# A change to a kernel

A Trainium2 kernel in raw Bass. Each change is traced through the code before it is run; then its result is given, and at the end why.

## The inputs

From the reference program:

~~~python
D_MODEL = 1024
BATCH = 1
SEQ = 512
DEPTH = 2
N_MIXERS = 2
EPS = 1e-6
SSM_EXPAND = 2
SSM_D_INNER = SSM_EXPAND * D_MODEL
SSM_HEAD_DIM = 64
SSM_HEADS = SSM_D_INNER // SSM_HEAD_DIM
SSM_GROUPS = 8
SSM_HEADS_PER_GROUP = SSM_HEADS // SSM_GROUPS
SSM_STATE = 128
SSM_CONV = 4
SSM_CHUNK = 128
SSM_BC_DIM = SSM_GROUPS * SSM_STATE
SSM_CONV_DIM = SSM_D_INNER + 2 * SSM_BC_DIM
SSM_IN_DIM = SSM_D_INNER + SSM_CONV_DIM + SSM_HEADS
ATT_HEAD_DIM = 64
ATT_Q_HEADS = D_MODEL // ATT_HEAD_DIM
ATT_KV_HEADS = 4
ATT_GQA = ATT_Q_HEADS // ATT_KV_HEADS
ATT_WIDTH = ATT_Q_HEADS * ATT_HEAD_DIM
ATT_KV_WIDTH = ATT_KV_HEADS * ATT_HEAD_DIM
ATT_IN_DIM = 2 * ATT_WIDTH + 2 * ATT_KV_WIDTH
WINDOW = 128
ATT_BLOCK = 128
ROPE_THETA = 500000.0
ROPE_DIM = ATT_HEAD_DIM // 4
N_SSM_LAYERS = (DEPTH + 1) // 2
N_ATT_LAYERS = DEPTH // 2
DEPTH_2 = 1
GDN_HEADS = 4
GDN_HEAD_DIM = 128
MLSTM_HEADS = 4
MLSTM_HEAD_DIM = 128
GDN_W = GDN_HEADS * GDN_HEAD_DIM
CONV_WIDTH = 4
GDN_CHUNK = 64
def setup_inputs(seed=0):
    out = dict(first_inputs(seed))
    for name, value in second_inputs(seed + 1).items():
        if name != "x":
            out[name + "_2"] = value
    return out
def setup_inputs(seed=0):
    import zlib
    import numpy as np
    out = dict(_drawn_inputs(seed))
    spreads = {}
    factors = {'att_sinks': 7.412,
     'norm_mix_w_2': 8.0,
     'gdn_norm_w_2': 22.122,
     'mlstm_i_bias_2': 41.374,
     'mlstm_norm_w_2': 64.0,
     'norm_xa_w_2': 22.646,
     'norm_mem_w_2': 22.414,
     'norm_ffn_w_2': 64.0,
     'peer_u_2': 2.676,
     'norm_final_w_2': 32.342}
    for name, (base, spread) in spreads.items():
        noise = np.random.default_rng([zlib.crc32(name.encode()), seed]).standard_normal(out[name].shape)
        drawn = base * np.exp(spread * noise) if base else spread * noise
        out[name] = __import__('jax').numpy.asarray(drawn.astype(out[name].dtype))
    for name, factor in factors.items():
        out[name] = (out[name] * factor).astype(out[name].dtype)
    return out
~~~

## The kernel

This version passes the check below. Parts that the changes do not touch are left out, as marked.

~~~python
from contextlib import ExitStack
import concourse.bass as bass
from concourse import mybir
F32 = mybir.dt.float32
F32R = mybir.dt.float32r
U32 = mybir.dt.uint32
I32 = mybir.dt.int32
ALU = mybir.AluOpType
ACT = mybir.ActivationFunctionType
AX = mybir.AxisListType
P = 128
SEQ = 512
TT = SEQ // P
D = 1024
DT = D // P
# ... lines 16 to 19 left out
DI = 2048
# ... lines 21 to 24 left out
XS_T, BC_T = DI // P, GROUPS * STATE // P
CM_T = XS_T + 2 * BC_T
# ... lines 27 to 40 left out
        self.eng, self.sem, self.n, self.turn = eng, sem, start, None
# ... lines 42 to 51 left out
        self.turn, self.n = (i, per, self.n), 0
# ... lines 53 to 55 left out
        self.turn, self.n = None, base + count * per
class Machine:
# ... lines 58 to 63 left out
        self.banks = [ctx.enter_context(nc.psum_tensor(f"bank{i}", [P, 512], F32)) for i in range(8)]
# ... lines 65 to 81 left out
        self.after = sb("after", [P, P])
# ... lines 83 to 95 left out
    def open_parts(self, scope):
        self.parts = scope.enter_context(self.nc.sbuf_tensor(f"w_parts_{self.unit}", [P, 2, 2, UNIT], F32R))
    def at(self, kb, name, shape, dtype=F32):
        return self.nc.alloc_sbuf_tensor_at(name, shape, dtype, offset=self.floor + int(kb * 1024))
    def place_parts(self):
        self.parts = self.at(PARTS_AT, f"w_parts_{self.unit}", [P, 2, 2, UNIT], F32R)
# ... lines 102 to 105 left out
    def row(self, name, width):
        return self.row_at(self.ins["row_at"][name], width)
    def row_at(self, at, width):
        r = self.ins["rows"]
        return bass.AP(tensor=r.tensor, offset=r.offset + at, ap=[[0, P], [1, width]])
# ... lines 111 to 130 left out
def split_weights(m, pool, n):
    u0 = m.split
    m.split += n
    zeros = m.zero[:, :].broadcast_to([P, UNIT])
    def four(i, first, fresh):
        for s in range(RING):
            pool.wait_ge(m.w_loaded[s], i * 16 + 16 * (first // RING + 1))
            pool.sem_inc(m.w_held, 1)
            if s >= 2 or not fresh:
                pool.wait_ge(m.w_used, i * RING + (first + s - 1))
                pool.sem_inc(m.w_held, 1)
            high, low = (m.parts[:, s % 2, x, :] for x in range(2))
            pool.tensor_tensor(high, m.ring[:, s, :], zeros, ALU.add).then_inc(m.w_high, 1)
            pool.wait_ge(m.w_high, i * RING + (first + s + 1))
            pool.sem_inc(m.w_held, 1)
            pool.tensor_tensor(low, m.ring[:, s, :], high, ALU.subtract).then_inc(m.w_split, 1)
    if u0 == 0:
        four(0, 0, True)
        u0, n = RING, n - RING
    with pool.Fori(0, n // RING) as i:
        four(i, u0, False)
def split_ahead(m, pool, n, parts=None, pause=None):
    for u in range(m.split, m.split + n):
        high, low = ((m.parts if parts is None else parts)[:, u % 2, x, :] for x in range(2))
        pool.wait_ge(m.w_loaded[u % RING], 16 * (u // RING + 1))
        if parts is None:
            pool.wait_ge(m.w_used, u - 1)
        pool.tensor_tensor(high, m.ring[:, u % RING, :], m.zero[:, :].broadcast_to([P, UNIT]), ALU.add).then_inc(m.w_high, 1)
        pool.wait_ge(m.w_high, u + 1)
        if pause is not None and u == m.split:
            pool.wait_ge(*pause)
        pool.tensor_tensor(low, m.ring[:, u % RING, :], high, ALU.subtract).then_inc(m.w_split, 1)
    m.split += n
PASSES = ((0, 0), (0, 1), (1, 0))
def columns_out(m, pe, n, rhs, width, free, free0, banks):
    u0 = m.unit
    m.unit += n
    with pe.Fori(0, n // RING) as i:
        for s in range(RING):
            pe.wait_ge(m.w_split, i * RING + (u0 + s + 1))
            pe.wait_ge(free, i * RING + (free0 + s))
            mm = column(m, pe, s, rhs, banks[s][:, 0:width])
            mm.then_inc(m.w_used, 1)
def column(m, pe, s, rhs, out, ready=None):
    for k in range(DT):
        if ready is not None:
            pe.wait_ge(ready, k + 1)
# ... lines 178 to 181 left out
def nothing(c, at):
    pass
def tokens_out(m, pe, chunks, kt, lhs, tiles, done, before_bank, bank_of, ready=None, after=nothing):
    for c in range(chunks):
        for kk in range(kt // 2):
            u = m.unit
            m.unit += 1
            pe.wait_ge(m.w_split, u + 1)
            if ready is not None and c == 0:
                pe.wait_ge(ready, 2 * kk + 2)
            for t in range(tiles):
                if kk == 0:
                    before_bank(c, t)
                for k in (2 * kk, 2 * kk + 1):
                    for a, b in PASSES:
                        mm = pe.matmul(bank_of(c, t)[:, :], lhs[a][:, k, t * P:(t + 1) * P],
                                       m.parts[:, u % 2, b, (k % 2) * 512:(k % 2 + 1) * 512],
                                       start=(k == 0 and (a, b) == PASSES[0]),
                                       stop=(k == kt - 1 and (a, b) == PASSES[-1]), skip_group_check=True)
                if kk == kt // 2 - 1:
                    if t < tiles - 1:
                        mm.then_inc(done, 1)
            mm.then_inc(m.w_used, 1)
            after(c, kk)
def wait_tokens(m, eng, u0, kt, tiles, done, c, t):
    if t < tiles - 1:
        eng.wait_ge(done, (tiles - 1) * c + t + 1)
    else:
        eng.wait_ge(m.w_used, u0 + (c + 1) * kt // 2)
class NormTurn:
    def __init__(self, m, c, name, src, turned, gain, tiles, width, banks, kb, kb_diag):
        self.m, self.src, self.turned = m, src, turned
        self.gain, self.tiles, self.width, self.banks = gain, tiles, width, banks
        self.diag = m.at(kb_diag, name + "_diag", [P, tiles, P])
        self.stat = m.at(kb_diag + 2, name + "_stat", [P, 3, tiles])
        self.squares = m.at(kb, name + "_squares", [P, tiles, width])
# ... lines 218 to 224 left out
    def vector(self, dve, step):
# ... lines 226 to 231 left out
        step(dve.tensor_scalar(st[:, 1, :], st[:, 0, :], 1.0 / self.width, EPS, ALU.mult, ALU.add))
# ... lines 233 to 240 left out
    def tensor(self, pe, ks):
        pe.wait_ge(self.diag_ready, self.tiles)
        for k in ks:
            if k >= len(self.banks):
                pe.wait_ge(self.turned_ready, k - len(self.banks) + 1)
            for t in range(self.tiles):
                mm = pe.matmul(self.banks[k % len(self.banks)][:, t * P:(t + 1) * P], self.src[:, t, k * P:(k + 1) * P],
                               self.diag[:, t, :], start=True, stop=True)
            mm.then_inc(self.turned_in_bank, 1)
    def scalar_turned(self, act):
        for k in range(self.width // P):
# ... lines 252 to 254 left out
    def vector_turned(self, dve):
        for k in range(self.width // P):
# ... lines 257 to 259 left out
class RootMean:
    def __init__(self, m, c, name, kb, pieces):
# ... lines 262 to 264 left out
        self.squared, self.mean_ready, self.ready = (m.sem(c, name + x) for x in ("_squared", "_mean", "_ready"))
# ... lines 266 to 280 left out
    def scalar(self, act):
        act.wait_ge(self.mean_ready, 1)
        act.activation(self.stat[:, 0, :], self.stat[:, 2, :], ACT.Sqrt).then_inc(self.ready, 1)
        act.wait_ge(self.ready, 1)
class RowOf:
    def __init__(self, m, c, name, kb, rms, bank):
        self.m, self.rms, self.bank = m, rms, bank
        self.diag = m.at(kb, name + "_diag", [P, TT, P])
        self.row = m.at(kb + 2, name + "_row", [P, SEQ])
        self.diag_ready, self.done = m.sem(c, name + "_diag"), m.sem(c, name + "_done")
    def vector_diag(self, dve):
        dve.wait_ge(self.rms.ready, 1)
        for t in range(TT):
            dve.tensor_scalar(self.diag[:, t, :], self.m.ident[:, :], self.rms.of(t), None, ALU.mult).then_inc(self.diag_ready, 1)
    def tensor(self, pe):
        pe.wait_ge(self.diag_ready, TT)
        for t in range(TT):
            mm = pe.matmul(self.bank[:, t * P:(t + 1) * P], self.m.ones[:, :], self.diag[:, t, :], start=True, stop=True)
        mm.then_inc(self.done, 1)
    def vector(self, dve, step):
        dve.wait_ge(self.done, 1)
        step(dve.tensor_copy(self.row[:, :], self.bank[:, :]))
class Turn:
    def __init__(self, m, c, name, src, h, gain, bank):
        self.m, self.src, self.h, self.gain, self.bank = m, src, h, gain, bank
        self.in_bank, self.high_ready, self.ready = (m.sem(c, name + x) for x in ("_in_bank", "_high", "_ready"))
    def tensor(self, pe, k, t):
        mm = pe.transpose(self.bank(k)[:, t * P:(t + 1) * P], self.src[:, t, k * P:(k + 1) * P], self.m.ident[:, :])
        if t == TT - 1:
            mm.then_inc(self.in_bank, 1)
    def scalar(self, act, k):
        act.wait_ge(self.in_bank, k + 1)
        act.activation(self.h[0][:, k, :], self.bank(k)[:, :], ACT.Copy, scale=self.gain(k)).then_inc(self.high_ready, 1)
    def vector(self, dve, k):
        dve.wait_ge(self.high_ready, k + 1)
# ... lines 316 to 321 stand in the diff
        self.out_done, self.added = m.sem(c, name + "_out_done"), m.sem(c, name + "_added")
        self.u0 = m.unit
        self.turn = Turn(m, c, name + "_turn", m.resid, h, gain, self.turn_bank)
    def bank_of(self, ch, t):
        return self.m.banks[(UPPER, LOWER)[ch] + t]
    def wait(self, eng, ch, t):
        wait_tokens(self.m, eng, self.u0, self.kt, TT, self.out_done, ch, t)
class PlainOut(Out):
    def __init__(self, m, c, name, kt, lhs, lhs_ready, h, gain, rms, junk):
        super().__init__(m, c, name, kt, lhs, lhs_ready, h, gain)
        self.rms, self.junk = rms, junk
    def turn_bank(self, k):
        return self.m.banks[UPPER + k % 4]
    def tensor(self, pe, before_bank=nothing, beside=nothing):
        def after(ch, kk):
            beside(ch, kk)
            if ch == 1 and kk < 2:
                pe.wait_ge(self.added, TT)
                for k in (2 * kk, 2 * kk + 1):
                    for t in range(TT):
                        self.turn.tensor(pe, k, t)
        tokens_out(self.m, pe, 2, self.kt, self.lhs, TT, self.out_done, before_bank, self.bank_of, self.lhs_ready, after)
        for t in range(TT):
            pe.wait_ge(self.added, TT + t + 1)
            for k in range(4, DT):
                if t == 0:
                    pe.wait_ge(self.turn.ready, k - 3)
                self.turn.tensor(pe, k, t)
    def vector(self, dve, step):
        for ch in range(2):
            for t in range(TT):
                self.wait(dve, ch, t)
                here = self.m.resid[:, t, ch * 512:(ch + 1) * 512]
                dve.tensor_tensor(here, here, self.bank_of(ch, t)[:, :], ALU.add).then_inc(self.added, 1)
# ... lines 356 to 373 left out
class NormedOut(Out):
    def __init__(self, m, c, name, kt, lhs, lhs_ready, h, gain, rms, y, junk, kb, post, extra=None):
        super().__init__(m, c, name, kt, lhs, lhs_ready, h, gain)
        self.rms, self.y, self.junk, self.extra = rms, y, junk, extra
# ... lines 378 to 381 left out
        self.gain_loaded, self.squared, self.mean_ready, self.rstd_ready = (m.sem(c, name + x) for x in
                                                                            ("_gain_loaded", "_squared", "_mean", "_rstd"))
    def turn_bank(self, k):
# ... lines 385 to 392 stand in the diff
                self.turn.tensor(pe, k, t)
    def vector(self, dve, step):
        st, y = self.stat, self.y
        dve.wait_ge(self.gain_loaded, 16)
        for ch in range(2):
            for t in range(TT):
                here = slice(ch * 512, (ch + 1) * 512)
                dve.wait_ge(self.squared, TT * ch + t + 1)
                last = dve.tensor_tensor(y[:, t, here], self.bank_of(ch, t)[:, :], self.gain_row[:, here], ALU.mult)
# ... lines 402 to 415 left out
    def scalar(self, act):
        for ch in range(2):
            for t in range(TT):
                self.wait(act, ch, t)
                act.activation(self.junk[:, t, ch * 512:(ch + 1) * 512], self.bank_of(ch, t)[:, :], ACT.Square,
# ... lines 421 to 452 left out
def mamba(m, mem_h):
    nc = m.nc
    with ExitStack() as c:
# ... lines 456 to 459 left out
        with ExitStack() as c2:
            conved = c2.enter_context(nc.sbuf_tensor("ssm_conved", [P, CM_T, SEQ], F32))
# ... lines 462 to 467 left out
def convolve(m, dve, step, tiles, u1, taps, bias, row, acc, silu_done, conv_done):
    tap_at = m.ins["col_at"][taps]
    dve.sem_inc(conv_done, 4)
    with dve.Fori(0, tiles // 4) as i:
        step.loop(i, 16)
        for b in range(4):
# ... lines 474 to 476 left out
            step(dve.tensor_tensor(bank, bank, row, ALU.mult))
# ... lines 478 to 483 left out
            for late in (1, 2):
                step(dve.scalar_tensor_tensor(half[:, late:], bank[:, 0:SEQ - late], tap(3 - late),
                                              half[:, late:], ALU.mult, ALU.add))
            dve.scalar_tensor_tensor(half[:, 3:], bank[:, 0:SEQ - 3], tap(0), half[:, 3:],
                                     ALU.mult, ALU.add).then_inc(conv_done, 1)
        step.end_loop(tiles // 4)
def silu_convolved(act, tiles, conved, acc, silu_done, conv_done):
    act.sem_inc(silu_done, 2)
    with act.Fori(0, tiles // 2) as i:
        for b in range(2):
            act.wait_ge(conv_done, i * 2 + (4 + b + 1))
# ... lines 495 to 500 left out
class SmallOut:
    def __init__(self, m, c, name, width, banks, kb):
        self.m, self.width, self.banks = m, width, banks
        self.w = m.at(kb, name + "_w", [P, DT, width])
        self.parts = m.at(kb + 1, name + "_w_parts", [P, 2, DT, width], F32R)
        self.narrow = m.at(kb + 3, name + "_narrow", [P, SEQ])
        self.loaded, self.split, self.done, self.copied = (m.sem(c, f"{name}_{n}") for n in
                                                           ("loaded", "split", "done", "copied"))
    def tensor(self, pe, h):
        wide, turned = self.banks
        pe.wait_ge(self.split, 2)
        for k in range(DT):
            for a, b in PASSES:
                mm = pe.matmul(wide[0:self.width, :], self.parts[:, a, k, :], h[b][:, k, :],
                               start=(k == 0 and (a, b) == PASSES[0]), stop=(k == DT - 1 and (a, b) == PASSES[-1]))
        mm.then_inc(self.done, 1)
        pe.wait_ge(self.copied, 1)
        for t in range(TT):
            mm = pe.transpose(turned[:, t * self.width:(t + 1) * self.width], self.narrow[0:self.width, t * P:(t + 1) * P],
                              self.m.ident[0:self.width, 0:self.width])
        mm.then_inc(self.done, 1)
    def scalar(self, act, dst, rms):
        act.wait_ge(self.done, 1)
        act.activation(self.narrow[0:self.width, :], self.banks[0][0:self.width, :], ACT.Copy).then_inc(self.copied, 1)
        act.wait_ge(self.done, 2)
        for t in range(TT):
            act.activation(dst[:, t, :], self.banks[1][:, t * self.width:(t + 1) * self.width], ACT.Copy, scale=rms.of(t))
def mamba_in(m, z_gate, conved, dt_raw, rows):
    nc, ins = m.nc, m.ins
    ZC = DI // 512
    with ExitStack() as c:
        sem = lambda n: m.sem(c, n)
        h = [m.at(H_AT + 16 * x, f"ssm_h_{y}", [P, DT, SEQ], F32R) for x, y in enumerate(("high", "low"))]
        m.place_parts()
# ... lines 535 to 541 stand in the diff
        junk = conved[:, 0:2 * TT, :].rearrange("p (t a) n -> p t (a n)", t=TT)
        u0 = m.unit
        u1 = u0 + 4 * ZC
        block = c.enter_context(nc.Block())
        @block.sync
        def _(sp):
# ... lines 548 to 553 left out
            for n, name in enumerate(("ssm_dt_bias", "ssm_a_log", "ssm_d")):
                sp.dma_start(rows[:, n, :], m.row(name, HEADS)).then_inc(rows_loaded, 16)
            stream_weights(m, sp, 4 * ZC + CM_T)
            sp.wait_ge(rows_loaded, 48)
        @block.gpsimd
        def _(pool):
            split_weights(m, pool, 4 * ZC + CM_T)
            split_small(pool, raw.w, raw.parts, raw.loaded, raw.split)
        @block.tensor
        def _(pe):
            for k in range(DT):
                if k % 2 == 0:
                    pe.wait_ge(m.x_loaded[k // 2], 16)
                if k >= 4:
                    pe.wait_ge(turn.ready, k - 3)
                for t in range(TT):
                    turn.tensor(pe, k, t)
            def before_bank(ch, t):
                if ch == 1 and t == 0:
# ... lines 573 to 582 stand in the diff
            step = m.steps(dve, m.dve_step)
            for k in range(DT):
                turn.vector(dve, k)
            rms.vector(dve, step)
            row.vector_diag(dve)
            row.vector(dve, step)
            convolve(m, dve, step, CM_T, u1, "ssm_conv_w", "ssm_conv_b", row.row[:, :], acc, silu_done, conv_done)
            m.keep(step)
        @block.scalar
        def _(act):
# ... lines 593 to 598 left out
            for ch in range(ZC):
                for t in range(TT):
                    wait_tokens(m, act, u0, DT, TT, z_done, ch, t)
                    act.activation(z_gate[:, t, ch * 512:(ch + 1) * 512], m.banks[4 * (ch % 2) + t][:, :],
                                   ACT.Silu, scale=rms.of(t)).then_inc(z_read, 1)
            silu_convolved(act, CM_T, conved, acc, silu_done, conv_done)
            raw.scalar(act, dt_raw, rms)
def mamba_scan(m, z_gate, conved, dt_raw, rows, xs):
    nc = m.nc
    GW = HPG * HD
    with ExitStack() as c:
# ... lines 610 to 619 left out
        with ExitStack() as cb:
# ... lines 621 to 632 left out
            bank_of = lambda j: turn_banks[j % len(turn_banks)]
# ... lines 634 to 637 left out
            def _(pe):
                for j in range(N_TURN):
# ... lines 640 to 642 left out
                    for t in range(TT):
                        mm = pe.transpose(bank_of(j)[:, t * P:(t + 1) * P], conved[:, j, t * P:(t + 1) * P], m.ident[:, :])
# ... lines 645 to 650 left out
            def _(dve):
                step = m.steps(dve, m.dve_step)
                def copies(first, last):
                    for j in range(first, last):
                        if dve_takes(j):
                            dve.wait_ge(turned, j + 1)
                            dve.tensor_copy(place(j), bank_of(j)[:, :].rearrange("p (t n) -> p t n", t=TT)).then_inc(by_dve, 1)
# ... lines 658 to 672 left out
            def _(act):
                step = m.steps(act, m.act_step)
                def copies(first, last):
                    for j in range(first, last):
                        if not dve_takes(j):
                            act.wait_ge(turned, j + 1)
                            act.activation(place(j), bank_of(j)[:, :].rearrange("p (t n) -> p t n", t=TT), ACT.Copy)\
# ... lines 680 to 828 left out
def mamba_out_attention_in(m, z_gate, mem_h):
    nc, ins = m.nc, m.ins
    qk, v, gate = (m.at(33, "att_qk", [P, TT, QW + KVW]), m.at(53, "att_v", [P, TT, KVW]), m.at(57, "att_gate", [P, TT, QW]))
    with ExitStack() as c:
        turned = [m.at(33 + 32 * x, f"ssm_y_{y}", [P, XS_T, SEQ], F32R) for x, y in enumerate(("high", "low"))]
        squares = m.at(H_AT, "ssm_gate_squares", [P, TT, DI])
        h = [m.at(H_AT + 16 * x, f"att_h_{y}", [P, DT, SEQ], F32R) for x, y in enumerate(("high", "low"))]
        m.place_parts()
        kt = XS_T
        sums, extra = m.at(97, "ssm_gate_sums", [P, TT]), m.at(97.0625, "ssm_gate_extra", [P, TT])
        summed = m.sem(c, "ssm_gate_summed")
        gturn = Turn(m, c, "ssm_gturn", z_gate, turned, lambda k: m.col("ssm_gate_norm", k), lambda k: m.banks[LOWER + k % 4])
        rms = RootMean(m, c, "att_norm", 97.25, 1)
        out = NormedOut(m, c, "ssm_o", kt, turned, gturn.ready, h, lambda k: m.col("pre_norm1", k), rms, z_gate[:, :, 0:D],
                        z_gate[:, :, D:], 98, "post_norm0", extra[:, :])
        project = AttentionIn(m, c, qk, v, gate, h, out.turn.ready, rms, m.unit + kt)
        mem = m.at(0, "xa_mem", [P, MT, D])
        mem_loaded = m.sem(c, "xa_mem_loaded")
        norm_m = NormTurn(m, c, "xa_mnorm", mem, mem_h, lambda k: m.col("norm_mem", k), MT, D, m.banks[LOWER:LOWER + 4], 24, 114)
        block = c.enter_context(nc.Block())
        @block.sync
        def _(sp):
            out.sync(sp)
            stream_weights(m, sp, kt)
            project.sync(sp)
        @block.gpsimd
        def _(pool):
            split_weights(m, pool, kt)
            split_ahead(m, pool, RING, pause=(out.added, TT))
# ... lines 858 to 869 stand in the diff
            step = m.steps(dve, m.dve_step)
            for k in range(kt):
                gturn.vector(dve, k)
# ... lines 873 to 881 left out
        def _(act):
            for k in range(kt):
                gturn.scalar(act, k)
# ... lines 885 to 895 left out
class PlainTurn:
    def __init__(self, m, c, name, src, turned, tiles, width, banks, gain=None):
        self.gain = gain
        self.m, self.src, self.turned, self.tiles, self.width, self.banks = m, src, turned, tiles, width, banks
# ... lines 900 to 902 left out
    def vector(self, dve, step):
        pass
    def scalar_sums(self, act):
# ... lines 906 to 913 stand in the diff
                mm = pe.transpose(self.banks[k % len(self.banks)][:, t * P:(t + 1) * P], self.src[:, t, k * P:(k + 1) * P],
                                  self.m.ident[:, :])
            mm.then_inc(self.turned_in_bank, 1)
    def scalar_turned(self, act):
        for k in range(self.width // P):
# ... lines 919 to 922 left out
    def vector_turned(self, dve):
        for k in range(self.width // P):
# ... lines 925 to 932 left out
def attention(m, qk, v, gate, mem_h):
    nc = m.nc
    turned = m.at(73, "att_turned", [P, (QW + KVW) // P, SEQ])
    attention_core(m, qk, v, gate, turned, mem_h)
    m.clear_signals()
class AttentionIn:
    CH = 5
    def __init__(self, m, c, qk, v, gate, h, h_ready, rms, u0):
        sem = lambda n: m.sem(c, n)
        self.m, self.qk, self.v, self.gate, self.h, self.h_ready, self.rms, self.u0 = m, qk, v, gate, h, h_ready, rms, u0
        self.units = self.CH * DT // 2
# ... lines 944 to 948 left out
        self.done, self.read, self.pos_loaded, self.sin_ready, self.ang_ready = (
            sem("att_in_done"), sem("att_in_read"), sem("att_pos_loaded"), sem("att_sin_ready"), sem("att_ang_ready"))
    def bank_of(self, ch, t):
        return self.m.banks[(UPPER, LOWER)[ch % 2] + t]
# ... lines 953 to 955 left out
    def tensor(self, pe, norm_m):
        def before_bank(ch, t):
            if ch == 0:
                pe.wait_ge(self.h_ready, max(2, t + 1))
            if ch >= 2:
                pe.wait_ge(self.read, TT * (ch - 2) + t + 1)
        def memory(ch, kk):
            if ch == self.CH - 1 and kk in (1, 2):
                pe.wait_ge(self.read, TT * (self.CH - 1))
                norm_m.tensor(pe, range(4 * kk - 4, 4 * kk))
        tokens_out(self.m, pe, self.CH, DT, self.h, TT, self.done, before_bank, self.bank_of, self.h_ready, memory)
    def scalar(self, act, norm_m):
# ... lines 968 to 970 left out
        for ch in range(self.CH):
            if ch == self.CH - 1:
                norm_m.scalar_turned(act)
            for t in range(TT):
                wait_tokens(self.m, act, self.u0, DT, TT, self.done, ch, t)
                bank, rstd = self.bank_of(ch, t), self.rms.of(t)
                if ch < 2:
                    act.activation(qk[:, t, ch * 512:(ch + 1) * 512], bank[:, :], ACT.Copy, scale=rstd).then_inc(self.read, 1)
                elif ch == 2:
                    act.activation(qk[:, t, QW:QW + KVW], bank[:, 0:KVW], ACT.Copy, scale=rstd)
                    act.activation(v[:, t, :], bank[:, KVW:2 * KVW], ACT.Copy, scale=rstd).then_inc(self.read, 1)
                else:
                    act.activation(gate[:, t, (ch - 3) * 512:(ch - 2) * 512], bank[:, :], ACT.Silu, scale=rstd)\
                       .then_inc(self.read, 1)
    def vector(self, dve, step):
# ... lines 986 to 1008 left out
        dve.wait_ge(self.read, 3 * TT)
# ... lines 1010 to 1021 left out
def attention_core(m, qk, v, gate, turned, mem_h):
# ... lines 1023 to 1025 left out
    with ExitStack() as c:
# ... lines 1027 to 1043 left out
        m.place_parts()
# ... lines 1045 to 1055 left out
        def _(sp):
            sp.dma_start(sinks[:, :], m.row("att_sinks", QH)).then_inc(sink_loaded, 16)
# ... lines 1058 to 1064 left out
        def _(pool):
            pool.memset(mask[:, :], 0.0).then_inc(mask_made, 1)
            pool.wait_ge(mask_made, 1)
            pool.affine_select(out=mask[:, 0:P], in_=mask[:, 0:P], compare_op=ALU.is_gt, fill=1e30, base=0,
                               pattern=[[1, P]], channel_multiplier=-1)
# ... lines 1070 to 1075 stand in the diff
                n, jj = units[u]
                if u >= 2:
                    pe.wait_ge(scores_read, u - 1)
                lo = lo_of(n)
# ... lines 1080 to 1190 left out
        def _(act):
# ... lines 1192 to 1203 left out
            for u in range(N):
# ... lines 1205 to 1218 left out
                if u in turn_after:
                    half, t = turn_after[u]
                    act.wait_ge(side_turned, 2 * half + t + 1)
# ... lines 1222 to 1228 stand in the diff
    nc = m.nc
    with ExitStack() as c:
        sb = lambda n, s, d=F32: c.enter_context(nc.sbuf_tensor(n, s, d))
        conved = sb("hyb_conved", [P, HC_T, SEQ])
# ... lines 1233 to 1247 left out
def attention_out_hybrid_in(m, qk, att_gate, conved, gate, v_one, small, rows):
    nc, ins = m.nc, m.ins
    with ExitStack() as c:
        sem = lambda n: m.sem(c, n)
        parts = [m.at(73 + 16 * x, f"att_turned_{y}", [P, DT, SEQ], F32R) for x, y in enumerate(("high", "low"))]
        h = [m.at(H_AT + 16 * x, f"hyb_h_{y}", [P, DT, SEQ], F32R) for x, y in enumerate(("high", "low"))]
        m.place_parts()
        kt = DT
        turn = PlainTurn(m, c, "att_oturn", att_gate, parts, TT, QW, m.banks[LOWER:LOWER + 4])
        rms = RootMean(m, c, "hyb_norm", 105, 1)
# ... lines 1258 to 1264 stand in the diff
        CH = 3
        u0 = m.unit + kt
        u1 = u0 + CH * DT // 2
        bank_of = lambda ch, t: m.banks[(UPPER, LOWER)[ch % 2] + t]
        block = c.enter_context(nc.Block())
        @block.sync
        def _(sp):
            out.sync(sp)
            sp.dma_start(raw.w[:, :, :], ins["hyb_w_small"]).then_inc(raw.loaded, 16)
            for n, name in enumerate(("gdn_dt_bias", "gdn_a_log", "mls_i_bias", "mls_f_bias")):
                sp.dma_start(rows[:, n, :], m.row(name, GH)).then_inc(rows_loaded, 16)
# ... lines 1276 to 1298 stand in the diff
            step = m.steps(dve, m.dve_step)
            turn.vector_turned(dve)
            out.vector(dve, step)
            row.vector_diag(dve)
            dve.memset(v_one[:, :, :, MD:MD + 1], 1.0)
            row.vector(dve, step)
            convolve(m, dve, step, HC_T, u1, "hyb_conv_w", None, row.row[:, :], acc, silu_done, conv_done)
# ... lines 1306 to 1308 left out
        def _(act):
            turn.scalar_turned(act)
            out.scalar(act)
            for ch in range(CH):
                for t in range(TT):
                    wait_tokens(m, act, u0, DT, TT, done, ch, t)
                    bank, rstd = bank_of(ch, t)[:, :], rms.of(t)
                    if ch == 0:
                        act.activation(gate[:, t, 0:512], bank, ACT.Silu, scale=rstd).then_inc(read, 1)
                    elif ch == 1:
                        act.activation(v_one[:, t, :, 0:MD], bank.rearrange("p (h d) -> p h d", h=MH), ACT.Copy, scale=rstd)\
                           .then_inc(read, 1)
                    else:
                        act.activation(gate[:, t, 512:], bank, ACT.Sigmoid, scale=rstd).then_inc(read, 1)
            silu_convolved(act, HC_T, conved, acc, silu_done, conv_done)
# ... lines 1324 to 1328 left out
def delta_net(m, c, conved, mixed, small, gates, rows, norm):
# ... lines 1330 to 1375 left out
    with ExitStack() as cb:
# ... lines 1377 to 1394 left out
        def bank_of(stage, ch):
# ... lines 1396 to 1398 left out
        def _(pe):
            mat = lambda X, ch: (lambda h: X[:, ch, h * P:(h + 1) * P])
            chunk = lambda X, ch: (lambda h: X[:, h, ch * P:(ch + 1) * P])
            def turn(bank, of, done):
                for n in range(4):
                    mm = pe.transpose(bank[:, n * P:(n + 1) * P], of(n), m.ident[:, :])
                mm.then_inc(done, 1)
            def four(bank, lhs, rhs, done):
                for h in range(GH):
                    mm = pe.matmul(bank[:, h * P:(h + 1) * P], lhs(h), rhs(h), start=True, stop=True)
                mm.then_inc(done, 1)
# ... lines 1410 to 1437 left out
            for stage, (lhs, rhs, _outs) in enumerate(inversion):
# ... lines 1439 to 1446 left out
                for ch in range(TT):
# ... lines 1448 to 1453 left out
                    four(bank_of(stage, ch), mat(lhs, ch), mat(rhs, ch), pe_done)
            pe.wait_ge(inputs_ready, 1)
            for ch in range(TT):
                pe.wait_ge(bank_read, TT * (LAST - 1) + ch + 1)
                four(bank_of(LAST, ch), lambda h: k_in[:, ch, h, :], mat(W3, ch), pe_done)
            pe.wait_ge(inputs_ready, 2)
            for ch in range(TT):
                pe.wait_ge(bank_read, TT * LAST + ch + 1)
                four(bank_of(LAST + 1, ch), mat(W3, ch), lambda h: v_tok[:, ch, h, :], pe_done)
# ... lines 1463 to 1504 left out
        def _(dve):
# ... lines 1506 to 1550 left out
            def result(stage, ch):
                dve.wait_ge(pe_done, TT * stage + ch + 1)
                return bank_of(stage, ch)[:, :]
# ... lines 1554 to 1850 left out
def mlstm(m, c, conved, mixed, v_one, gates, norm):
# ... lines 1852 to 1860 left out
    with ExitStack() as cb:
# ... lines 1862 to 1951 left out
                if t + 2 < TT:
                    weigh(t + 2)
                norm.scalar_rstd(act, 1, tile(t), t + 2)
# ... lines 1955 to 1960 stand in the diff
            for t in range(TT):
                norm.gpsimd_gate(pool, t)
            for t in range(TT - 1):
# ... lines 1964 to 2018 left out
def hybrid_out_cross_in(m, mixed, gate, conved):
    nc, ins = m.nc, m.ins
    q_ch, k_ch, v_tok = m.at(0, "xa_q", [P, DT, SEQ]), m.at(81, "xa_k", [P, DT, MEM]), m.at(56, "xa_v", [P, MT, D])
    with ExitStack() as c:
        sem = lambda n: m.sem(c, n)
        turned = [m.at(90 + 16 * x, f"hyb_turned_{y}", [P, DT, SEQ], F32R) for x, y in enumerate(("high", "low"))]
        h = [m.at(H_AT + 16 * x, f"xa_h_{y}", [P, DT, SEQ], F32R) for x, y in enumerate(("high", "low"))]
        m.place_parts()
        rms = RootMean(m, c, "xa_norm", 89, 2)
        turn = PlainTurn(m, c, "hyb_hturn", mixed[:, :, :, :].rearrange("p t h d -> p t (h d)"), turned, TT, D,
                         m.banks[LOWER:LOWER + 4], lambda k: m.col("hyb_gains", k))
        out = PlainOut(m, c, "hyb_o", DT, turned, turn.turned_ready, h, lambda k: m.col("norm_xa", k), rms, gate)
        q_copied, kept_loaded = sem("xa_q_copied"), sem("xa_kept_loaded")
        u_q = m.unit + DT
        block = c.enter_context(nc.Block())
        @block.sync
        def _(sp):
            sp.dma_start(v_tok[:, :, :].rearrange("p t d -> p (t d)"), m.kept[0]).then_inc(kept_loaded, 16)
            sp.dma_start(k_ch[:, :, :].rearrange("p k n -> p (k n)"), m.kept[1]).then_inc(kept_loaded, 16)
            stream_weights(m, sp, 2 * DT)
# ... lines 2039 to 2049 stand in the diff
                    pe.wait_ge(q_copied, k - 3)
                column(m, pe, m.unit % RING, h, m.banks[LOWER + k % 4][:, :], out.turn.ready if k == 0 else None)\
                    .then_inc(m.w_used, 1)
# ... lines 2053 to 2060 left out
        def _(act):
            turn.scalar_turned(act)
            out.scalar(act)
            for k in range(DT):
                act.wait_ge(m.w_used, u_q + k + 1)
                act.activation(q_ch[:, k, :], m.banks[LOWER + k % 4][:, :], ACT.Copy).then_inc(q_copied, 1)
    return q_ch, k_ch, v_tok, rms
def cross_attention(m, q_ch, k_ch, v_tok, rms):
    o_ch = [m.at(90 + 16 * x, f"xa_o_{y}", [P, DT, SEQ], F32R) for x, y in enumerate(("high", "low"))]
# ... lines 2070 to 2072 left out
def cross_core(m, q_ch, k_ch, v_tok, o_ch, rms):
# ... lines 2074 to 2079 left out
    m.place_parts()
    with ExitStack() as c:
        sem = lambda n: m.sem(c, n)
        p = m.at(16, "xa_p", [P, 2, 2, MEM])
        pt = m.at(20, "xa_pt", [P, XH, MT, SEQ])
# ... lines 2085 to 2087 left out
        scores_done, max_ready, exp_done, p_ready, turned, turn_read, out_done = (
# ... lines 2089 to 2092 left out
        def _(pool):
            pool.wait_ge(exp_done, N)
            split_ahead(m, pool, AHEAD)
        @block.tensor
        def _(pe):
            def out(j):
# ... lines 2099 to 2101 left out
                mm.then_inc(out_done, 1)
# ... lines 2103 to 2155 left out
        def _(act):
            def high(j):
                act.wait_ge(out_done, j + 1)
# ... lines 2159 to 2198 left out
def row_of(j):
    def row(n):
        return n % FIRST_ROWS if n < SWITCH else (n - SWITCH + FIRST_ROWS) % ROWS
    return row(j), sum(row(n) == row(j) for n in range(j))
# ... lines 2203 to 2328 left out
class PairMean(RootMean):
# ... lines 2330 to 2335 left out
    def scalar(self, act, pair):
        here = slice(2 * pair, 2 * pair + 2)
        act.wait_ge(self.mean_ready, pair + 1)
        act.activation(self.stat[:, 0, here], self.stat[:, 2, here], ACT.Sqrt).then_inc(self.ready, 1)
        act.wait_ge(self.ready, pair + 1)
class PairOut(Out):
    def __init__(self, m, c, name, lhs, h, gain, rms, junk):
        super().__init__(m, c, name, DT, lhs, None, h, gain)
        self.rms, self.junk = rms, junk
# ... lines 2345 to 2349 left out
    def gpsimd(self, pool):
        m = self.m
        for u in range(self.u0 + AHEAD, self.u0 + DT):
# ... lines 2353 to 2359 left out
    def tensor_unit(self, pe, ch, kk, tiles):
        m = self.m
        u = self.u0 + 4 * ch + kk
        pe.wait_ge(m.w_split, u + 1)
        for t in tiles:
            for k in (2 * kk, 2 * kk + 1):
                for a, b in PASSES:
                    mm = pe.matmul(self.bank_of(ch, t)[:, :], self.lhs[a][:, k, t * P:(t + 1) * P],
# ... lines 2368 to 2370 left out
            if kk == 3 and t < TT - 1:
                mm.then_inc(self.out_done, 1)
            if t == TT - 1:
                mm.then_inc(m.w_used, 1)
    def tensor_front(self, pe):
        for kk in range(4):
            self.tensor_unit(pe, 0, kk, range(TT))
        for kk in range(4):
            self.tensor_unit(pe, 1, kk, (0, 1))
            if kk < 2:
                pe.wait_ge(self.added, TT)
                for k in (2 * kk, 2 * kk + 1):
# ... lines 2383 to 2385 left out
    def tensor_turn(self, pe, pair):
        for k in range(4, DT):
            if k == 4:
                pe.wait_ge(self.added, TT + 2 * pair + 2)
            if pair == 0:
                pe.wait_ge(self.turn.ready, k - 3)
# ... lines 2392 to 2394 left out
    def add(self, dve, ch, t):
        self.wait(dve, ch, t)
        here = self.m.resid[:, t, ch * 512:(ch + 1) * 512]
        dve.tensor_tensor(here, here, self.bank_of(ch, t)[:, :], ALU.add).then_inc(self.added, 1)
# ... lines 2399 to 2431 left out
class Queries:
    def __init__(self, m, c, h, rms, out, choice):
        sem = lambda n: m.sem(c, n)
        self.m, self.h, self.rms, self.out, self.choice = m, h, rms, out, choice
        self.keys = m.at(40, "peer_keys", [P, HP, KEYS])
        self.q = m.at(48, "peer_q", [P, 2, SEQ])
# ... lines 2438 to 2459 left out
    def tensor_half(self, pe, x, back):
# ... lines 2461 to 2464 left out
        for k in range(DT):
            if x == 0 and k >= 4:
                pe.wait_ge(self.out.pair_ready, 4 * back + k - 3)
            elif x == 0 and not back:
                pe.wait_ge(self.out.turn.ready, k + 1)
# ... lines 2470 to 2492 left out
        to = self.choice.sc_back if back else self.choice.sc_front
# ... lines 2494 to 2530 left out
def peer(m, o_ch):
    nc, ins = m.nc, m.ins
    with ExitStack() as c:
# ... lines 2534 to 2537 left out
        h = [m.at(H_AT + 16 * x, f"peer_h_{y}", [P, DT, SEQ], F32R) for x, y in enumerate(("high", "low"))]
        gain = [m.at(kb, f"peer_gain{n}", [P, D]) for n, kb in enumerate((8, 154))]
        rms = PairMean(m, c, "peer_norm", 31, 2)
# ... lines 2541 to 2549 left out
        def _(sp):
            stream_weights(m, sp, DT)
            sp.dma_start(gain[0][:, :], m.row("norm_ffn", D)).then_inc(gain_loaded, 16)
# ... lines 2553 to 2555 left out
            sp.dma_start(gain[1][:, :], m.row("norm_ffn", D)).then_inc(gain_loaded, 16)
# ... lines 2557 to 2559 left out
        def _(pool):
# ... lines 2561 to 2568 left out
            for j in range(TT * SLOTS):
                if x < HP and j == 2 * column_step(x) - 1:
                    split_ahead(m, pool, 1)
# ... lines 2572 to 2582 left out
        def _(pe):
# ... lines 2584 to 2591 left out
            for kk in range(1, 4):
                out.tensor_unit(pe, 1, kk, (2, 3))
# ... lines 2594 to 2650 left out
        def _(dve):
# ... lines 2652 to 2673 left out
            dve.wait_ge(rms.ready, 1)
# ... lines 2675 to 2683 left out
            for what, n, at in work:
# ... lines 2685 to 2692 left out
                elif what == "tokens":
                    dve.wait_ge(gain_loaded, 32)
                    dve.wait_ge(rms.ready, 2)
# ... lines 2696 to 2702 left out
class Experts:
# ... lines 2704 to 2724 left out
    def sync(self, sp):
        sp.dma_start(self.gain, self.m.row("norm_final", D)).then_inc(self.gain_loaded, 16)
# ... lines 2727 to 2730 left out
    def gpsimd(self, pool, j):
        t, slot = slot_of(j)
        row, _ = row_of(j)
# ... lines 2734 to 2737 left out
        pool.indirect_dma_start(self.rows[row][:, :], None, self.m.ins["peer_uv"],
                                bass.IndirectOffsetOnAxis(ap=self.choice.ids[:, t, slot:slot + 1], axis=0))\
            .then_inc(self.loaded[row], 16)
    def vector(self, dve, step):
# ... lines 2742 to 2753 left out
        if h < ROUNDS:
            for r in range(GROUP):
                j = h * GROUP + r
                row, use = row_of(j)
                dve.wait_ge(self.loaded[row], 16 * (use + 1))
                mine = self.rows[row][:, 0:D]
# ... lines 2760 to 2798 left out
    def tensor(self, pe):
        h = self.pe_at
        self.pe_at += 1
        if not 1 <= h <= ROUNDS:
            return
        for r in range(GROUP):
            j = (h - 1) * GROUP + r
            t, slot = slot_of(j)
            row, _ = row_of(j)
            pe.wait_ge(self.diag_ready, j + 1)
            for half in range(2):
                mm = pe.matmul(self.m.banks[2 * t + half][:, :], self.diag[:, j % (2 * GROUP), :],
                               self.rows[row][:, D + half * 512:D + (half + 1) * 512],
                               start=(slot == 0), stop=(slot == SLOTS - 1), skip_group_check=True)
            mm.then_inc(self.row_used, 1)
def column_units(w):
    import numpy as np
    kt, n = w.shape[0] // P, w.shape[1] // P
    return np.ascontiguousarray(w.reshape(kt, P, n, P).transpose(2, 1, 0, 3)).reshape(n, P, kt * P)
def token_units(w):
    import numpy as np
    kt, n = w.shape[0] // P, w.shape[1] // 512
    return np.ascontiguousarray(w.reshape(kt // 2, 2, P, n, 512).transpose(3, 0, 2, 1, 4)).reshape(n * kt // 2, P, UNIT)
def lay_out(a):
    import numpy as np
    units, col, row = [], [], []
# ... lines 2825 to 2828 left out
    def add_row(name, v):
        row_at[name] = sum(x.shape[0] for x in row)
        row.append(v.reshape(-1))
# ... lines 2832 to 2836 left out
    units += [token_units(w[:, 0:DI]), column_units(w[:, DI:DI + CM_T * P])]
    arrays = {"ssm_w_dt": w[:, DI + CM_T * P:].reshape(DT, P, HEADS).transpose(1, 0, 2)}
# ... lines 2839 to 2881 left out
    arrays["x"] = a["x"].reshape(SEQ, D)
    arrays["weights"] = np.concatenate(units)
    arrays["cols"] = np.concatenate(col, axis=1)
    arrays["rows"] = np.concatenate(row)[None, :]
# ... lines 2886 to 2893 left out
        q_ch, k_ch, v_tok, rms = hybrid(m, qk, gate)
# ... lines 2895 to 2897 left out
def kernel(**inputs):
# ... lines 2899 to 2908 left out
    out = nc.dram_tensor("out_0", (SEQ, D), F32, kind="ExternalOutput").ap()
# ... lines 2910 to 2912 left out
~~~

## The check

Each version is built for the chip and then run in the instruction-level simulator with its race detector on. The run must end, and the outputs must be finite and agree with the reference within bounds. A version can fail by a data race, a semaphore race, a deadlock, NaN or inf, wrong values, a read of memory that it has not written, or a refusal by the build. The simulator fills memory that was never written with NaN and refuses most reads of bytes that still belong to an earlier tile.

## Change 1, to the kernel above

~~~diff
--- before.py
+++ after.py
@@ -316,6 +316,7 @@
         dve.scalar_tensor_tensor(self.h[1][:, k, :], self.bank(k)[:, :], self.gain(k), self.h[0][:, k, :],
                                  ALU.mult, ALU.subtract).then_inc(self.ready, 1)
 LOWER, UPPER = 0, 4
+AHEAD = 2
 class Out:
     def __init__(self, m, c, name, kt, lhs, lhs_ready, h, gain):
         self.m, self.kt, self.lhs, self.lhs_ready = m, kt, lhs, lhs_ready
@@ -385,8 +386,8 @@
         return self.m.banks[(UPPER + k) % 8]
     def sync(self, sp):
         sp.dma_start(self.gain_row[:, :], self.m.row(self.post, D)).then_inc(self.gain_loaded, 16)
-    def tensor(self, pe, before_bank=nothing):
-        tokens_out(self.m, pe, 2, self.kt, self.lhs, TT, self.out_done, before_bank, self.bank_of, self.lhs_ready)
+    def tensor(self, pe, before_bank=nothing, beside=nothing):
+        tokens_out(self.m, pe, 2, self.kt, self.lhs, TT, self.out_done, before_bank, self.bank_of, self.lhs_ready, beside)
         for t in range(TT):
             pe.wait_ge(self.added, t + 1)
             for k in range(DT):
@@ -535,7 +536,7 @@
         raw = SmallOut(m, c, "ssm_dt_in", HEADS, m.banks[4:6], 97)
         acc = m.at(102, "ssm_acc", [P, 2, SEQ])
         rms = RootMean(m, c, "ssm_norm", 110, 1)
-        row = RowOf(m, c, "ssm_rstd", 111, rms, m.banks[6])
+        row = RowOf(m, c, "ssm_rstd", 111, rms, m.banks[LOWER + 3])
         turn = Turn(m, c, "ssm_turn", m.resid, h, lambda k: m.col("pre_norm0", k), lambda k: m.banks[UPPER + k % 4])
         z_done, z_read, rows_loaded = sem("ssm_z_done"), sem("ssm_z_read"), sem("ssm_rows_loaded")
         conv_done, silu_done = sem("ssm_conv_done"), sem("ssm_silu_done")
@@ -573,10 +574,13 @@
                     pe.wait_ge(turn.ready, DT)
                 if ch >= 2:
                     pe.wait_ge(z_read, 4 * (ch - 2) + t + 1)
-            tokens_out(m, pe, ZC, DT, h, TT, z_done, before_bank, lambda ch, t: m.banks[4 * (ch % 2) + t], turn.ready)
+            def spread_scale(ch, kk):
+                if ch == ZC - 1 and kk == 1:
+                    pe.wait_ge(z_read, 4 * (ZC - 1))
+                    row.tensor(pe)
+            tokens_out(m, pe, ZC, DT, h, TT, z_done, before_bank, lambda ch, t: m.banks[4 * (ch % 2) + t], turn.ready, spread_scale)
+            columns_out(m, pe, CM_T, h, SEQ, conv_done, 1, m.banks[0:4])
             pe.wait_ge(z_read, 4 * ZC)
-            row.tensor(pe)
-            columns_out(m, pe, CM_T, h, SEQ, conv_done, 1, m.banks[0:4])
             raw.tensor(pe, h)
         @block.vector
         def _(dve):
@@ -858,12 +862,18 @@
             split_weights(m, pool, project.units - RING)
         @block.tensor
         def _(pe):
-            for k in range(kt):
-                if k >= 4:
-                    pe.wait_ge(gturn.ready, k - 3)
-                for t in range(TT):
-                    gturn.tensor(pe, k, t)
-            out.tensor(pe)
+            def turn_gated(ks):
+                for k in ks:
+                    if k >= 4:
+                        pe.wait_ge(gturn.ready, k - 3)
+                    for t in range(TT):
+                        gturn.tensor(pe, k, t)
+            def beside(ch, kk):
+                if ch == 0 and kk < kt // 2 - TURNED_FIRST // 2:
+                    turn_gated(range(2 * kk + TURNED_FIRST, 2 * kk + TURNED_FIRST + 2))
+            TURNED_FIRST = 8
+            turn_gated(range(TURNED_FIRST))
+            out.tensor(pe, beside=beside)
             project.tensor(pe, norm_m)
         @block.vector
         def _(dve):
@@ -906,8 +916,8 @@
         pass
     def scalar_rstd(self, act):
         pass
-    def tensor(self, pe):
-        for k in range(self.width // P):
+    def tensor(self, pe, ks):
+        for k in ks:
             if k >= len(self.banks):
                 pe.wait_ge(self.turned_ready, k - len(self.banks) + 1)
             for t in range(self.tiles):
@@ -1070,6 +1080,7 @@
             pool.affine_select(out=mask[:, P:], in_=mask[:, P:], compare_op=ALU.is_ge, fill=1e30, base=0,
                                pattern=[[-1, P]], channel_multiplier=1).then_inc(mask_made, 1)
             split_weights(m, pool, N)
+            split_ahead(m, pool, AHEAD)
         @block.tensor
         def _(pe):
             def scores(u):
@@ -1222,7 +1233,6 @@
                     act.activation(mem_v[:, t, half * 512:(half + 1) * 512], side[:, :], ACT.Copy).then_inc(side_copied, 1)
             turned_copy(N - 1)
 MT = MEM // P
-AHEAD = 2
 HC_T = 3 * GH + 2 * MH
 NL = 2 * GH
 def hybrid(m, qk, gate):
@@ -1258,7 +1268,7 @@
         out = NormedOut(m, c, "att_o", kt, parts, turn.turned_ready, h, lambda k: m.col("norm_mix", k), rms, qk[:, :, 0:D],
                         conved[:, 0:8, :].rearrange("p (t a) n -> p t (a n)", t=TT), 106, "post_norm1")
         raw = SmallOut(m, c, "hyb_small_in", 16, m.banks[4:6], 110.5)
-        row = RowOf(m, c, "hyb_rstd", 116, rms, m.banks[6])
+        row = RowOf(m, c, "hyb_rstd", 116, rms, m.banks[LOWER + 3])
         acc = m.at(73, "hyb_acc", [P, 2, SEQ])
         done, read, rows_loaded = sem("hyb_in_done"), sem("hyb_in_read"), sem("hyb_rows_loaded")
         conv_done, silu_done = sem("hyb_conv_done"), sem("hyb_silu_done")
@@ -1276,23 +1286,26 @@
             stream_weights(m, sp, kt + CH * DT // 2 + HC_T)
         @block.gpsimd
         def _(pool):
-            split_weights(m, pool, kt)
+            split_ahead(m, pool, kt - AHEAD)
             split_ahead(m, pool, RING, pause=(out.added, TT))
             split_small(pool, raw.w, raw.parts, raw.loaded, raw.split)
             split_weights(m, pool, CH * DT // 2 + HC_T - RING)
         @block.tensor
         def _(pe):
-            turn.tensor(pe)
-            out.tensor(pe)
+            turn.tensor(pe, range(4))
+            out.tensor(pe, beside=lambda ch, kk: turn.tensor(pe, (2 * kk + 4, 2 * kk + 5)) if ch == 0 and kk < 2 else None)
             def before_bank(ch, t):
                 if ch == 0:
                     pe.wait_ge(out.turn.ready, max(2, t + 1))
                 if ch >= 2:
                     pe.wait_ge(read, TT * (ch - 2) + t + 1)
-            tokens_out(m, pe, CH, DT, h, TT, done, before_bank, bank_of, out.turn.ready)
+            def spread_scale(ch, kk):
+                if ch == CH - 1 and kk == 1:
+                    pe.wait_ge(read, TT * (CH - 1))
+                    row.tensor(pe)
+            tokens_out(m, pe, CH, DT, h, TT, done, before_bank, bank_of, out.turn.ready, spread_scale)
+            columns_out(m, pe, HC_T, h, SEQ, conv_done, 1, m.banks[0:4])
             pe.wait_ge(read, TT * CH)
-            row.tensor(pe)
-            columns_out(m, pe, HC_T, h, SEQ, conv_done, 1, m.banks[0:4])
             raw.tensor(pe, h)
         @block.vector
         def _(dve):
@@ -1955,6 +1968,7 @@
         @block.gpsimd
         def _(pool):
             step = m.steps(pool, m.pool_step)
+            split_ahead(m, pool, AHEAD)
             for ch in range(TT):
                 pool.wait_ge(fade_ready, ch + 1)
                 pool.tensor_tensor(fade[:, ch, :, :], fade[:, ch, :, :], again(m.upto[:, :], MH), ALU.mult).then_inc(low_ready, 1)
@@ -2039,11 +2053,12 @@
             sp.wait_ge(kept_loaded, 32)
         @block.gpsimd
         def _(pool):
-            split_weights(m, pool, 2 * DT)
+            split_ahead(m, pool, DT - AHEAD)
+            split_weights(m, pool, DT)
         @block.tensor
         def _(pe):
-            turn.tensor(pe)
-            out.tensor(pe)
+            turn.tensor(pe, range(4))
+            out.tensor(pe, beside=lambda ch, kk: turn.tensor(pe, (2 * kk + 4, 2 * kk + 5)) if ch == 0 and kk < 2 else None)
             for k in range(DT):
                 pe.wait_ge(m.w_split, m.unit + 1)
                 if k >= 4:
~~~

### Trace

1. Diff in order.
 - `AHEAD = 2` moves up beside `LOWER, UPPER`.
 - `NormedOut.tensor` gains `beside`, passed to `tokens_out` as `after`.
 - `mamba_in`: `row` goes from bank 6 to bank 3. `row.tensor` moves inside the last z chunk, `columns_out` follows directly, and the `z_read` 16 wait now stands before `raw.tensor`.
 - `mamba_out_attention_in`: 8 gated transposes come first; the other 8 are spread over chunk 0.
 - `PlainTurn.tensor` takes `ks`.
 - `attention_core`: pool adds `split_ahead(m, pool, AHEAD)`.
 - The old `AHEAD` line goes.
 - `attention_out_hybrid_in`: `row` to bank 3, `split_ahead(kt - AHEAD)`, spread transposes, `row.tensor` moved.
 - `mlstm`: pool adds `split_ahead(AHEAD)` first.
 - `hybrid_out_cross_in`: `split_ahead(DT - AHEAD)` then `split_weights(DT)`, and spread transposes.

2. `AHEAD` and `beside`. The constant is module-level, and its readers run later inside functions. `tokens_out` calls `after(c, kk)` with two arguments. `nothing`, both lambdas and the named functions take two.

3. `mamba_in`, bank 3. ZC = 4 and chunk banks are `4 * (ch % 2) + t`: chunks 0 and 2 use banks 0-3, chunks 1 and 3 use banks 4-7. Could the row matmul hit bank 3 while ScalarE still reads chunk 2? The hook fires at ch 3, kk 1 after `pe.wait_ge(z_read, 12)`. The twelfth increment is chunk 2, t = 3, which is the bank 3 read. Chunk 3's open groups sit in banks 4-7. The Trainium skill's PSUM page confines what `first_mm` clears to one bank, so those partial sums survive.

4. Can that wait block for ever? Chunk 2's t = 3 read needs `w_used` at u0 + 12, given by the last unit of chunk 2, already issued. `row.tensor` waits `diag_ready` 4. DVE produces it in `row.vector_diag`, after `turn.vector` and `rms.vector` and a wait on `rms.ready`. ScalarE uses `rms.of(t)` in the z loop, so the statistic precedes it. No cycle.

5. Bank 3 again: `columns_out` writes banks 0-3, and DVE copies the row out of bank 3. Is copy before column ordered? Slot s waits `conv_done >= 1 + s`, so bank 3 needs 4. The only first source is `dve.sem_inc(conv_done, 4)`, at the head of `convolve`, after `step(dve.tensor_copy(self.row...))`. A sequencer increment alone would not prove that the copy completed, so `step` must wait. Its body is left out. But `convolve` ends with a bare `scalar_tensor_tensor` reading `half` just written by a `step`, and the next op after the row copy reads `row`. Both need `step` to wait at the call. Closed by that pairing.

6. Removed wait: `z_read` 16 no longer precedes the columns. Columns touch banks 0-3 only; chunk 3's reads are of banks 4-7. `raw` uses banks 4 and 5 and still follows the wait. Earlier DVE convolution writes `acc`, but in `convolve` it is gated by `silu_done`, credited by ScalarE after the z loop.

7. Gated transposes, kt = 16. First k = 0..7, each from k = 4 waiting `gturn.ready >= k - 3`. Then `beside` fires for ch 0, kk < 8 - 4 = 4: kk 0 gives 8, 9; kk 1 gives 10, 11; kk 3 gives 14, 15. All 16 appear once. Unit kk waits `ready >= 2kk + 2`; at kk 0 eight are turned, at kk 4 sixteen are. Turn banks are 0-3, chunk 0 banks 4-7. Chunk 1 enters banks 0-3 after unit kk 7 has waited `ready >= 16`, so the last readers are done.

8. `junk` and `y` are halves of `z_gate`, the transposes' source. Could a square overwrite it before transposes 8-15 read it? ScalarE waits `out_done`, incremented at kk = 7. Transposes end at kk 3 on the same PE queue, and matmuls complete in program order by the skill's TensorE page. Ordered.

9. `PlainTurn` with `ks`. `range(4)`, then (4,5) at kk 0 and (6,7) at kk 1. Unit needs are 2, 4, 6, 8 against issued 4, 6, 8, 8. k = 4 waits `turned_ready >= 1`, freeing bank 0. Chunk 1 reaches banks 0-3 after `ready >= 8`. Both printed constructions pass `ks`. In `hybrid_out_cross_in`, `PlainOut.after` calls `beside` first; its own turns are at ch 1.

10. Hybrid row, CH = 3: chunk 1 is in banks 0-3, chunk 2 in banks 4-7. The hook at ch 2, kk 1 waits `read >= 8`, so bank 3 is drained. Columns then use banks 0-3, and `raw` waits `read` 12. `hyb_acc` at 73 covers `att_turned`; DVE reaches it after `row.done`, later on PE than all `out` matmuls.

11. Split alignment. `four` uses s as ring slot, so `m.split` must be a multiple of RING there. RING is 4, since `banks[s]` runs over four banks. `attention_core` adds 2, then kt - 2 = 6 makes 8, then RING, then 12 + 20 - 4 = 28. Next 2 + 6 = 8, then `split_weights(8)`. All aligned.

12. Are the two early units loaded in time? `stream_weights` is left out. `cross_core` already splits AHEAD units before `peer`'s `stream_weights(m, sp, DT)`, with no stream printed for it, so the stream appears to run ahead of the splits. Before the change, equal stream and split counts in the stages from `mamba_out_attention_in` to `hybrid_out_cross_in` keep that lead. The new calls need two units, as `cross_core` does.

13. Parts slots. Unit u goes to u % 2 after `w_used >= u - 1`. In `attention_core` the N own units are consumed by its PE; in `mlstm` all earlier units were used in the block of `attention_out_hybrid_in`. The consumer waits `w_split`. `place_parts` later gives a new handle at the same `PARTS_AT`, so the same bytes. Its name carries `self.unit`, which differs between these stages.

14. Does anything in `mlstm` own the bytes at `PARTS_AT` after the split? `attention_core` calls `place_parts` itself; `mlstm` prints none and uses the handle from `attention_out_hybrid_in`. Its placements are left out. `conved`, `gate` and other live tensors coexisted with parts in that earlier stage, so only tensors placed after it, such as `mlstm`'s own scratch, could collide. Nothing printed shows that it does.

15. Weighing: no printed line gives a fault. The riskiest shown access is the row in bank 3 against z reads and columns, closed by `pe.wait_ge(z_read, 4 * (ZC - 1))` and the `conv_done` credit after the stepped copy. The residual risk is unseen scratch in `mlstm` over the parts. The forecast is a pass.

Verdict before the run: it passes the check (chance of passing: 76 in 100).

### Result

The version read memory that it had not written, or went out of bounds.

~~~text
RuntimeError: Attempt to read data for sbuf tensor w_parts_100_5931 (id: 91) accessed memory that's potentially conflicting with
  - w_parts_84_4476 (line 99, 
~~~

## Trying a fix

The message, cut after "(line 99,", says that a read through `w_parts_100` met bytes of `w_parts_84`. Line 99 is the allocation in `at`. Names carry `self.unit`: 48 after `mamba_in`, plus 16 and 20 gives 84 at `attention_core`; its 16 units, as the names imply, give 100 at `attention_out_hybrid_in`. The new `split_ahead(m, pool, AHEAD)` in `attention_core` writes high and low parts through `w_parts_84`. `m.place_parts()` then makes another tensor over the same bytes, and `out.tensor` reads the two units through it. Step 13 took equal bytes as enough. A repair must keep one handle from split to matmul. `mlstm` has the same slip: it writes through the hybrid stage's handle before `hybrid_out_cross_in` places `w_parts_140`. Dropping both placements keeps the early splits; `cross_core` places before its own.

~~~diff
--- before.py
+++ after.py
@@ -1262,5 +1262,4 @@
         parts = [m.at(73 + 16 * x, f"att_turned_{y}", [P, DT, SEQ], F32R) for x, y in enumerate(("high", "low"))]
         h = [m.at(H_AT + 16 * x, f"hyb_h_{y}", [P, DT, SEQ], F32R) for x, y in enumerate(("high", "low"))]
-        m.place_parts()
         kt = DT
         turn = PlainTurn(m, c, "att_oturn", att_gate, parts, TT, QW, m.banks[LOWER:LOWER + 4])
@@ -2038,5 +2037,4 @@
         turned = [m.at(90 + 16 * x, f"hyb_turned_{y}", [P, DT, SEQ], F32R) for x, y in enumerate(("high", "low"))]
         h = [m.at(H_AT + 16 * x, f"xa_h_{y}", [P, DT, SEQ], F32R) for x, y in enumerate(("high", "low"))]
-        m.place_parts()
         rms = RootMean(m, c, "xa_norm", 89, 2)
         turn = PlainTurn(m, c, "hyb_hturn", mixed[:, :, :, :].rearrange("p t h d -> p t (h d)"), turned, TT, D,
~~~

With both placements gone, `m.parts` stays `w_parts_84` from `attention_core` until `cross_core`, so early splits and their matmuls name one tensor. No address or count changes, and nothing printed between replaces the handle. The risk that remains is the left-out scratch of `mlstm`: if it lies over the parts after the early split, a second refusal or wrong values would show, hidden so far by the first fault. A pass is the likelier outcome. Chance of passing: 80 in 100.

The patched version passed the check.

The run confirms that one handle from split to matmul passes, and it bears out no fault in the scratch of `mlstm`, whose placements are left out. The patched version was not run on a chip. It quiets the check: addresses, instructions and waits stay as they were. It gives up no early split. No run kept the `hybrid_out_cross_in` placement with the other one gone, so it is not proven that this placement would have been refused too.

## Why change 1 failed

The check's own rule decides: most reads of bytes that still belong to an earlier tile are refused, as this matmul's was, whatever their address. Before the change, the pool of `attention_out_hybrid_in` and of `hybrid_out_cross_in` split all units of its stage after that stage's `m.place_parts()`, so writer and reader shared a name.

By the code only the checker objects: the new handle moves no data, and `w_split` orders the read after the write. The repair changes no address or order, so for a chip it only satisfies the check.

The trace in hindsight. Step 13 went wrong. It noted that "`place_parts` later gives a new handle at the same `PARTS_AT`, so the same bytes" and closed on equal addresses, where the stated check makes the second name the failure itself. The differing `self.unit`, cited as harmless, only labels the tensors: each `place_parts` call allocates a separate one.

The printed code showed it: `split_ahead(m, pool, AHEAD)` in `attention_core`, `m.place_parts()` in the next stage, then `split_ahead(m, pool, kt - AHEAD)`, which splits only the remaining six units.

Step 14 saw that `mlstm` keeps the earlier handle but asked only about scratch, and missed that `hybrid_out_cross_in` places another. Step 12 cited `cross_core` as precedent for load timing only; `peer` prints no `place_parts` between split and use. Step 15's "no printed line gives a fault" is therefore false, and the residual risk it named was not the one that failed. The bank ordering of step 3 and the alignment of step 11 hold.

To carry over. When a change moves a producer into an earlier stage, check whether the buffer is allocated again between the write and the read: under this checker the same bytes under a second name are still the earlier tile's data.
